# A change to a kernel

A Trainium2 kernel in raw Bass. Each change is traced through the code before it is run; then its result is given, and at the end why.

## The inputs

From the reference program:

~~~python
D_MODEL = 1024
BATCH = 1
SEQ = 512
DEPTH = 2
DEC_BATCH = 8
DEC_SEQ = 4
PAST_LEN = 2048
PAGE_SIZE = 128
HEAD_DIM = 64
N_Q_HEADS = 12
N_KV_HEADS = 4
GQA_GROUP = N_Q_HEADS // N_KV_HEADS
WINDOW = 128
Q_BLOCK = WINDOW
ROPE_THETA = 10000.0
CONV_CH = N_Q_HEADS * HEAD_DIM
CONV_W = 3
N_MEM = 256
N_X_HEADS = 4
X_DIM = N_X_HEADS * HEAD_DIM
D_FF = 4 * D_MODEL
N_MIXERS = 2
N_ATT_LAYERS = (DEPTH + 1) // 2
N_CONV_LAYERS = DEPTH // 2
ATT_IN = N_Q_HEADS * HEAD_DIM + 2 * N_KV_HEADS * HEAD_DIM + X_DIM
CONV_IN = 3 * CONV_CH + X_DIM
MIX_OUT = CONV_CH + X_DIM
EPS = 1e-6
NEG = -1e30
kernel_name = "hybrid_swa_sink_shortconv_memxattn_step"
_drawn_inputs = setup_inputs
def setup_inputs(seed: int = 0) -> dict:
    key = jax.random.key(seed)
    ks = jax.random.split(key, 24)
    f32 = jnp.float32
    def nrm(k, shape, scale=1.0):
        return jax.random.normal(k, shape, f32) * scale
    def gain(k, shape):
        return 1.0 + 0.05 * jax.random.normal(k, shape, f32)
    return {
        "x_prompt": nrm(ks[0], (BATCH, SEQ, D_MODEL)),
        "x_sample": nrm(ks[1], (DEC_BATCH, DEC_SEQ, D_MODEL)),
        "mem_prompt": nrm(ks[2], (BATCH, N_MEM, D_MODEL)),
        "cache_swa_k": nrm(ks[3], (N_ATT_LAYERS, DEC_BATCH, WINDOW, N_KV_HEADS, HEAD_DIM)),
        "cache_swa_v": nrm(ks[4], (N_ATT_LAYERS, DEC_BATCH, WINDOW, N_KV_HEADS, HEAD_DIM)),
        "state_conv": nrm(ks[5], (N_CONV_LAYERS, DEC_BATCH, CONV_W - 1, CONV_CH)),
        "cache_mem_k": nrm(ks[6], (DEPTH, DEC_BATCH, N_MEM, N_X_HEADS, HEAD_DIM)),
        "cache_mem_v": nrm(ks[7], (DEPTH, DEC_BATCH, N_MEM, N_X_HEADS, HEAD_DIM)),
        "norm_mix": gain(ks[8], (DEPTH, D_MODEL)),
        "w_in_att": nrm(ks[9], (N_ATT_LAYERS, D_MODEL, ATT_IN), D_MODEL ** -0.5),
        "q_norm_att": gain(ks[10], (N_ATT_LAYERS, HEAD_DIM)),
        "k_norm_att": gain(ks[11], (N_ATT_LAYERS, HEAD_DIM)),
        "sinks": nrm(ks[12], (N_ATT_LAYERS, N_Q_HEADS), 0.5),
        "w_in_conv": nrm(ks[13], (N_CONV_LAYERS, D_MODEL, CONV_IN), D_MODEL ** -0.5),
        "conv_w": nrm(ks[14], (N_CONV_LAYERS, CONV_W, CONV_CH), CONV_W ** -0.5),
        "norm_mem": gain(ks[15], (DEPTH, D_MODEL)),
        "w_mem_kv": nrm(ks[16], (DEPTH, D_MODEL, 2 * X_DIM), D_MODEL ** -0.5),
        "q_norm_x": gain(ks[17], (DEPTH, HEAD_DIM)),
        "k_norm_x": gain(ks[18], (DEPTH, HEAD_DIM)),
        "w_out": nrm(ks[19], (DEPTH, MIX_OUT, D_MODEL), MIX_OUT ** -0.5),
        "norm_mlp": gain(ks[20], (DEPTH, D_MODEL)),
        "w_up": nrm(ks[21], (DEPTH, D_MODEL, D_FF), D_MODEL ** -0.5),
        "w_down": nrm(ks[22], (DEPTH, D_FF, D_MODEL), D_FF ** -0.5),
    }
def setup_inputs(seed=0):
    import zlib
    import numpy as np
    out = dict(_drawn_inputs(seed))
    spreads = {}
    factors = {'q_norm_att': 5.609, 'sinks': 8.0, 'q_norm_x': 8.0}
    for name, (base, spread) in spreads.items():
        noise = np.random.default_rng([zlib.crc32(name.encode()), seed]).standard_normal(out[name].shape)
        drawn = base * np.exp(spread * noise) if base else spread * noise
        out[name] = __import__('jax').numpy.asarray(drawn.astype(out[name].dtype))
    for name, factor in factors.items():
        out[name] = (out[name] * factor).astype(out[name].dtype)
    return out
~~~

## The kernel

This version passes the check below. Parts that the changes do not touch are left out, as marked.

~~~python
from contextlib import ExitStack
import numpy as np
import concourse.bass as bass
from concourse import mybir
D = 1024
SEQ = 512
SB, ST = 8, 4
NS = SB * ST
NT = SEQ + NS
HALF = NT // 2
KC = D // 128
NMEM = 256
HD = 64
NQH, NKV, NXH = 12, 4, 4
GRP = NQH // NKV
CONVC = NQH * HD // 128
# ... lines 17 to 19 left out
QROW = 32
PAST = 2048
EPS = 1e-6
NEG = -1e30
SCALE = HD ** -0.5
DUO = 256
Q_MEM, Q_ATT, Q_OUT0 = 0, 2, 5
# ... lines 27 to 32 left out
C_HG = C_G + 48
C_CW = C_HG + 6
C_SINK = C_CW + 18
C_SROW = C_SINK + 12
C_IDENT = C_SROW + 4
# ... lines 38 to 42 left out
C_ST = C_BLK + 2 * SB
C_EPS = C_ST + 96
C_ZERO = C_EPS + 1
C_N = C_ZERO + 1
def build_kernel(nc, xT, memT, wst, cst, rope, swakT, swav, xkT, xv, yT, o_kp, o_vp, o_cp, o_mk, o_mv,
# ... lines 48 to 51 left out
    def place(name, shape, dt=f32, at=None):
        size = int(np.prod(shape[1:])) * 4
        where = base[0] if at is None else at
        if at is None:
            base[0] += (size + 31) // 32 * 32
            assert base[0] <= nc.sbuf_usable_end, (name, base[0], nc.sbuf_usable_end)
        return nc.alloc_sbuf_tensor_at(name, shape, dt, offset=where), where
    X, _ = place("x_res", [128, KC, NT])
    act_hl, at_act = [], []
    for i in range(2):
        hi, where = place(f"act{i}_hi", [128, KC, NT], f32r)
        lo, _ = place(f"act{i}_lo", [128, KC, NT], f32r)
        act_hl.append((hi, lo))
        at_act.append(where)
    z0, _ = place("z0", [128, 12, NT], at=at_act[1])
    sm1, _ = place("sm1", [128, 6, 260], at=at_act[1] + 12 * NT * 4)
    z1, _ = place("z1", [128, 2, NT], at=at_act[0])
    at_v = at_act[0] + 2 * NT * 4
    vconv, _ = place("vconv", [128, 2, SEQ + 8], at=at_v)
    at_s = at_v + 2 * (SEQ + 8) * 4
    sconv, _ = place("sconv", [128, CONVC, SB, ST + 2], at=at_s)
    oconv, _ = place("oconv", [128, CONVC, NT], at=at_s + CONVC * SB * (ST + 2) * 4)
    qpad1, _ = place("qpad1", [128, 2, SB, QROW], at=at_s + CONVC * (SB * (ST + 2) + NT) * 4)
    Zs = [z0, z1]
    NORM_TO = [0, 1, 1, 0]
    stage, _ = place("w_stage", [128, 2, KC, DUO])
    w_hi, at_whi = place("w_hi", [128, 2, KC, DUO], f32r)
    w_lo, at_wlo = place("w_lo", [128, 2, KC, DUO], f32r)
    wf_hl = [place(f"wf{i}", [128, 8, KC // 2, 128], f32r, at=w)[0] for i, w in enumerate((at_whi, at_wlo))]
    rstd, at_rstd = place("rstd", [128, NT])
    ptx, _ = place("ptx", [128, 2, 256], at=at_rstd)
    psq, at_psq = place("psq", [128, NT])
    pacc, _ = place("pacc", [128, NT])
    msq, at_msq = place("msq", [128, KC, NMEM])
    wsum, _ = place("w_sum", [128, 4, KC // 2, 128], at=at_msq)
    sm0, _ = place("sm0", [128, 6, 260], at=at_psq)
    sm2, _ = place("sm2", [128, 6, 260], at=at_psq + 6 * 260 * 4)
    sm = [sm0, sm1, sm2]
    tmp, at_tmp = place("tmp", [128, 6, NT])
    qs, _ = place("qs", [128, 2, SB, QROW], at=at_tmp)
# ... lines 92 to 97 stand in the diff
    vp, at_vp = place("vp", [128, 4, NKV * HD])
    vn, _ = place("vn", [128, NKV * HD])
    xrows = [place(f"xrows{l}", [128, 2, NXH * HD], at=at_tmp + b * NT * 4)[0] for l, b in enumerate((4, 1))]
    ocross, _ = place("ocross", [128, 2, NT], at=at_vp)
    kt, at_kt = place("kt", [128, 2, SB, 132])
    memx, _ = place("memx", [128, KC, NMEM], at=at_kt)
    vb, at_vb = place("vb", [128, SB, NKV * HD])
    at_x2 = (at_vp + 31) // 32 * 32
    XF_SIZE = (KC // 2) * HALF * 4
    xf_hl = [[place(f"xf{l}_{i}", [128, 4, KC // 2, HALF], f32r, at=at_act[1 - l] + i * KC * NT * 4)[0] for i in range(2)]
             for l in range(2)]
    xf2_hl = [place(f"xf2_{i}", [128, 3, KC // 2, HALF], f32r, at=at_x2 + 3 * XF_SIZE * i)[0] for i in range(2)]
    kxs = [place(f"kx{i}", [128, 2, 4, NMEM], at=w)[0] for i, w in enumerate((at_kt, at_vb))]
    vxs = [place(f"vx{i}", [128, 2, 4, NXH * HD], at=w)[0] for i, w in enumerate((at_kt, at_vb))]
    pt, at_pt = place("pt", [128, 2, 2, 768])
    cs, _ = place("cs", [128, 2, NT], at=at_pt)
    st, _ = place("st", [128, 3, 3, 6])
    mst, _ = place("mst", [128, 4])
    kst, _ = place("kst", [128, 2, 3, NXH])
    tails, _ = place("tails", [128, CONVC, 2])
    stails, _ = place("stails", [128, CONVC, SB, 2])
    with ExitStack() as ctx:
        def sem(name):
            return ctx.enter_context(nc.semaphore(name))
        zps = [ctx.enter_context(nc.psum_tensor(f"zps{i}", [128, 2, 512], f32)) for i in range(2)]
        tps = ctx.enter_context(nc.psum_tensor("tps", [128, 2, 512], f32))
# ... lines 124 to 137 stand in the diff
        n_sq, n_ms, n_sd, n_out = (sem("n_" + s) for s in ("sq", "ms", "sd", "out"))
        r_sw, r_out = [sem(f"r_sw{i}") for i in range(2)], sem("r_out")
        v_t, v_out = sem("v_t"), sem("v_out")
        ch = sem("dve_chain")
        u_sq, u_hi, u_lo = sem("u_sq"), sem("u_hi"), sem("u_lo")
        w_sum12, w_sum34, w_sum1, w_sum2 = sem("w_sum12"), sem("w_sum34"), sem("w_sum1"), sem("w_sum2")
        w_hi_a11, w_hi_s12, w_hi_s34 = (sem("w_hi_" + s) for s in ("a11", "s12", "s34"))
        w_lo_a11, w_lo_s12, w_lo_s34 = (sem("w_lo_" + s) for s in ("a11", "s12", "s34"))
        x_raw, x_his, x_los = sem("x_raw"), sem("x_his"), sem("x_los")
        x_sq, x_add = sem("x_sq"), sem("x_add")
        prod = {i: sem(f"prod_{i}") for i in (1, 2, 5, 6, 7)}
        t1_out, u2_out, u5_out = sem("t1_out"), sem("u2_out"), sem("u5_out")
        c11_out, c12_out, c22_out, h2_out, u_relu = (sem(s) for s in ("c11_out", "c12_out", "c22_out", "h2_out", "u_relu"))
        y_mul, u_sq2 = sem("y_mul"), sem("u_sq2")
        g_s, g_max, g_exp, g_r, g_p, g_pv, g_t, g_pt, g_o, g_ohi, g_olo = (
            sem("g_" + s) for s in ("s", "max", "exp", "r", "p", "pv", "t", "pt", "o", "ohi", "olo"))
        qp_rdy, kt_new = sem("qp_rdy"), sem("kt_new")
        c_o, c_tail, c_read, c_hi, c_lo = (sem("c_" + s) for s in ("o", "tail", "read", "hi", "lo"))
        b_out, kp_out, win_out, vn_out, stored = (sem(s) for s in ("b_out", "kp_out", "win_out", "vn_out", "stored"))
        z_half, y_half = sem("z_half"), sem("y_half")
        y_out, st_rdy = sem("y_out"), sem("st_rdy")
# ... lines 159 to 165 stand in the diff
            return con[a:b, C_HG + i:C_HG + i + 1]
        def tap(j, c):
            return con[:, C_CW + 6 * j + c:C_CW + 6 * j + c + 1]
        def halves(ap2d):
            return ap2d.rearrange("p (h t) -> p h t", h=2)
        def zp(slot, n=HALF):
            return zps[slot][:, :, 0:n]
        def full(eng, q, p):
            eng.wait_ge(z_full[p % 2], q * 2 + (p // 2 + 1))
        def taken(eng, q, p):
            eng.wait_ge(z_free[p % 2], q * 2 + (p // 2 + 1))
# ... lines 177 to 220 left out
            return q0 + i // 4, i % 4
        def key_raw(tb):
            return tmp[:, 4, tb * 256:(tb + 1) * 256]
        def key_sq(tb):
# ... lines 225 to 232 stand in the diff
        GR += [("swa", 3, 0), ("sx", 0, 0), ("swa", 3, 1)] + [("xp", 0, hf) for hf in range(4)]
        G_L1 = len(GR)
        GR += [("sx", 1, 0)] + [("xp", 1, hf) for hf in range(4)]
        NGR = len(GR)
# ... lines 237 to 243 left out
        def first_sink(j):
            kind, a, b = GR[j]
            return {"swa": 6 * b, "ss": NQH}.get(kind)
# ... lines 247 to 249 left out
        def scaled(j, p):
            done = [scaled_by(i, u) for i in range(j) for u in range(2 * pairs(i))] + [scaled_by(j, u) for u in range(2 * p + 2)]
# ... lines 252 to 325 left out
        def slot(j):
            return j % 3 if j < G_L1 else j % 2 * 2
        L1 = range(G_L1, len(GR))
        EARLY = 3
# ... lines 330 to 339 stand in the diff
                        sp.wait_ge(w_los[d], q)
                        sp.dma_start(stage[:, d].rearrange("p k n -> p (k n)"),
                                     wst.rearrange("a p k n -> (a p) (k n)")[bass.ds(q * 256 + d * 128, 128), :]
                                     ).then_inc(w_in[d], 16)
            weights(1, Q_ATT + 2)
            for l in range(2):
                sp.wait_ge(mk_out, 4)
                sp.dma_start(o_mk[l].rearrange("(c f) d n -> (f d) c n", f=2), memk[:, l, :, :]).then_inc(stored, 16)
                for p in (2, 3):
                    taken(sp, Q_MEM + l, p)
                sp.dma_start(o_mv[l], memv[:, l, :, :]).then_inc(stored, 16)
            sp.wait_ge(ld["vb"], 16)
            sp.dma_start(o_vs.rearrange("b s d -> s b d"), vb[ST:128, :, :]).then_inc(win_out, 16)
            weights(Q_ATT + 2, Q_OUT0 + 1)
            sp.wait_ge(r_out, 2)
            sp.dma_start(o_kp, z0[:, 0:2, SEQ - 128:SEQ]).then_inc(kp_out, 16)
            sp.wait_ge(kt_new, 2)
            sp.dma_start(o_ks, kt[:, :, :, ST:132]).then_inc(win_out, 16)
# ... lines 358 to 362 left out
        def _(pe):
# ... lines 364 to 367 left out
            def panel(q, p, hi, lo, c0=0, c1=NT, ready=None, order=range(KC), between=None):
                d, slot, w = p // 2, p % 2, (p % 2) * 128
                if p % 2 == 0:
                    pe.wait_ge(w_los[d], q + 1)
                pe.wait_ge(z_free[slot], q * 2 + p // 2)
                parts = 2 if c1 - c0 > 512 else 1
                n = (c1 - c0) // parts
                for j, k in enumerate(order):
                    if ready is not None:
                        pe.wait_ge(*ready(j))
                    for i, (w_, r_) in enumerate(((w_hi, hi), (w_hi, lo), (w_lo, hi))):
                        for h in range(parts):
                            mm = pe.matmul(zps[slot][:, h, 0:n], w_[:, d, k, w:w + 128],
                                           r_[:, k, c0 + h * n:c0 + (h + 1) * n],
                                           start=(j == 0 and i == 0), stop=(j == KC - 1 and i == 2))
                    if j == KC - 1:
                        mm.then_inc(z_full[slot], 1)
                    if between is not None:
                        between(j, mm)
# ... lines 387 to 396 stand in the diff
                for h in range(parts):
                    mm = pe.matmul(tps[:, h, 0:w], ones, pacc[:, h * w:(h + 1) * w], start=True, stop=True)
                mm.then_inc(s_full, 1)
                tfree[0] = (s_sd, n)
            def headsum(n):
                pe.wait_ge(n_sq, n + 1)
                take(tfree)
                for h in range(2):
# ... lines 405 to 434 stand in the diff
                tb = m % 2
                pe.wait_ge(k_n, m + 1)
                if m >= 2:
                    pe.wait_ge(mk_out, m - 1)
                for c in range(2):
                    mm = pe.transpose(ops[:, tb, c * 128:(c + 1) * 128], key_normed(tb)[:, c * 128:(c + 1) * 128], ident)
                mm.then_inc(k_t, 1)
                ofree[0] = (mk_out, m + 1)
# ... lines 443 to 449 left out
            def score_pair(j, p):
# ... lines 451 to 461 left out
                if kind == "swa":
                    pe.wait_ge(r_out, 5 if j == 0 else 8)
                    for hf in range(2):
                        r = slice(64 * hf, 64 * hf + 64)
                        mm = pe.matmul(score_cols(j, p, hf), z0[r, 2 + b * 3 + p, a * 128:(a + 1) * 128],
                                       z0[r, b, max(a - 1, 0) * 128:(a + 1) * 128], start=True, stop=True)
                if kind == "xp":
                    pe.wait_ge(n_out, N_QX[a] + 2)
                    pe.wait_ge(mk_out, 4)
                    for hf in range(2):
                        r, t = slice(64 * hf, 64 * hf + 64), b % 2 * 2 + p
                        mm = pe.matmul(score_cols(j, p, hf), Zs[a][r, (8 if a == 0 else 0) + b // 2, t * 128:(t + 1) * 128],
                                       memk[r, a, b // 2, :], start=True, stop=True)
                if kind == "ss":
                    pe.wait_ge(kt_new, 2)
                    pe.wait_ge(qp_rdy, 1)
                    for hf in range(2):
                        for i in range(4):
                            mm = pe.matmul(score_cols(j, p, hf)[32 * i:32 * i + 32, :], qs[:, p, 4 * hf + i, :],
                                           kt[:, p, 4 * hf + i, :], start=True, stop=True)
                if kind == "sx":
                    pe.wait_ge(qp_rdy, 2 + a)
                    for hb in range(2):
                        pe.wait_ge(ld[f"kx{hb}"], 16 * (a + 1))
                        for hp in range(2):
                            for i in range(4):
                                mm = pe.matmul(score_cols(j, p, hb)[32 * i:32 * i + 32, :], (qpad0, qpad1)[a][:, hp, 4 * hb + i, :],
# ... lines 489 to 492 left out
            def turn_pair(j, p):
# ... lines 494 to 506 left out
                for i in range(2):
                    u = 2 * p + i
                    for t in range(width(j) // 128):
                        mm = pe.transpose(bank[:, t * 256 + i * 128:t * 256 + (i + 1) * 128], sm[slot(j)][:, u, t * 128:(t + 1) * 128], ident)
# ... lines 511 to 608 left out
            def panel_by_halves(q, p, hi, lo):
                d, slot, w = p // 2, p % 2, (p % 2) * 128
                pe.wait_ge(z_free[slot], q * 2 + p // 2)
                for h in range(2):
                    for k in range(KC):
                        for i, (w_, r_) in enumerate(((w_hi, hi), (w_hi, lo), (w_lo, hi))):
                            mm = pe.matmul(zps[slot][:, h, 0:HALF], w_[:, d, k, w:w + 128], r_[:, k, h * HALF:(h + 1) * HALF],
                                           start=(k == 0 and i == 0), stop=(k == KC - 1 and i == 2))
                    mm.then_inc((z_half, z_full[slot])[h], 1)
            def product(i, bank, l, begin, fresh, done, n=0):
                fw, fx = PRODUCTS[i]
                fw = fw[n % 2] if i == 1 else fw
                for a in range(KC // 2):
                    if fresh:
                        pe.wait_ge(x_los, 24 * l + 6 * a + X_STEP[i])
                    for j, (pw, px) in enumerate(((0, 0), (0, 1), (1, 0))):
                        mm = pe.matmul(bank, wf_hl[pw][:, fw, a, :], x_form(l, px, fx, a)[:, 0, :], start=(begin and a == 0 and j == 0),
# ... lines 626 to 660 left out
            def mlp_group(q, l, u0, early=False, fresh=False, stat=None):
# ... lines 662 to 680 left out
                for m in range(8):
                    if m == 0:
                        pe.wait_ge(z_free[1], q * 2 + 3)
                    if m == 7:
                        panel_by_halves(q + (2 + m // 4), m % 4, *act_hl[l])
                    else:
                        panel(q + (2 + m // 4), m % 4, *act_hl[l], ready=(lambda k: (u_lo, u0 * 2 + (k + 1))) if m == 0 else None)
            def mlp(q0, l, stat):
                mlp_group(q0, l, 16 * l, early=l == 0, fresh=True, stat=stat)
                with nc.Fori(1, GROUPS, engines=[mybir.EngineType.PE], hint_back_edge=True) as g:
# ... lines 691 to 707 stand in the diff
                    headsum(i - 1)
                if i == 10:
                    for p in range(pairs(0)):
# ... lines 711 to 716 left out
            def chunk_read(k, mm):
                if k < EARLY:
                    mm.then_inc(c_read, 1)
            for i in range(20):
                panel(Q_CONV + i // 4, i % 4, *act_hl[1], ready=normed(2) if i == 0 else None,
# ... lines 722 to 741 left out
        def _(dve):
            chained = [0]
            def link(ins):
                chained[0] += 1
                ins.then_inc(ch, 1)
                dve.wait_ge(ch, chained[0])
            def split_lo(q, d):
                dve.wait_ge(w_his[d], q + 1)
                dve.tensor_tensor(w_lo[:, d], stage[:, d], w_hi[:, d].bitcast(f32), ALU.subtract).then_inc(w_los[d], 1)
# ... lines 751 to 785 left out
            def take_scaled(q, p, out, cols=NT):
                full(dve, q, p)
                if cols > 512:
                    ins = dve.tensor_tensor(halves(out), zp(p % 2), halves(rstd[:, :]), ALU.mult)
                else:
                    ins = dve.tensor_tensor(out, zps[p % 2][:, 0, 0:cols], rstd[:, 0:cols], ALU.mult)
# ... lines 792 to 796 left out
            def head_norm(n):
# ... lines 798 to 800 left out
                link(dve.reciprocal(tmp[:, 3, :], tmp[:, 2, :]))
                if n != N_QX[0] + 1:
                    head_norm_out(n)
            def head_norm_out(n):
                src = norm_src(n)
                dve.scalar_tensor_tensor(out=src, in0=src, scalar=hgain(norm_gain(n)), in1=tmp[:, 3, :],
                                         op0=ALU.mult, op1=ALU.mult).then_inc(n_out, 1)
            def key_sums(m):
                dve.wait_ge(k_sq, m + 1)
                dve.tensor_reduce(kst[:, m % 2, 0, :], by_head(key_sq(m % 2)), mybir.AxisListType.X, ALU.add).then_inc(k_ms, 1)
            def key_norm(m):
                dve.wait_ge(k_sd, m + 1)
                dve.reciprocal(kst[:, m % 2, 2, :], kst[:, m % 2, 1, :]).then_inc(k_r, 1)
                dve.wait_ge(k_r, m + 1)
                if m >= 2:
# ... lines 816 to 826 stand in the diff
                dve.scalar_tensor_tensor(out=lo[:, k, :], in0=X[:, k, :], scalar=gain(norm, k),
                                         in1=hi[:, k, :].bitcast(f32), op0=ALU.mult, op1=ALU.subtract).then_inc(a_los, 1)
            def residual(q, m):
                p = m % 4
                full(dve, q + m // 4, p)
                dve.wait_ge(z_free[p % 2], (q + m // 4) * 2 + p // 2)
                dve.tensor_tensor(halves(X[:, m, :]), zp(p % 2), halves(X[:, m, :]), ALU.add).then_inc(z_free[p % 2], 1)
            def scaled_residual(q, m):
                p = m % 4
                full(dve, q + m // 4, p)
                dve.tensor_tensor(halves(tmp[:, 0, :]), zp(p % 2), halves(rstd[:, :]), ALU.mult).then_inc(y_mul, 1)
                return p
            def max_pair(j, p):
                kind, w, b = GR[j][0], width(j), slot(j)
                if 0 < j < G_L1:
                    dve.wait_ge(g_s, PAIR0[j] + p + 1)
                elif p == 0:
# ... lines 844 to 850 left out
                for hf in range(2):
# ... lines 852 to 858 left out
                    first = 3.0e38 if n0 is None else nsink[:, n0 + u:n0 + u + 1]
# ... lines 860 to 866 left out
            def scale(j):
# ... lines 868 to 873 left out
            def product_lo(n):
# ... lines 875 to 878 left out
                for dst, src in product_parts(n):
                    ins = dve.tensor_tensor(dst(lo, 0), src, dst(hi, 0).bitcast(f32), ALU.subtract)
# ... lines 881 to 927 left out
            def add_square(l, k):
# ... lines 929 to 931 left out
                ins = dve.tensor_tensor(pacc[:, :], pacc[:, :], (psq, rstd)[k % 2][:, :], ALU.add).then_inc(x_add, 1)
# ... lines 933 to 996 left out
            def mlp_group(q, l, u0, y0, stat=None, then=None, more=True, last=False):
# ... lines 998 to 1030 left out
                for m in range(8):
# ... lines 1032 to 1045 left out
                    dve.tensor_tensor(X[:, m, :], tmp[:, 0, :], X[:, m, :], ALU.add).then_inc(z_free[p % 2], 1)
                    dve.wait_ge(z_free[p % 2], (q + (2 + m // 4)) * 2 + (p // 2 + 1))
                    if then:
                        norm_lo(then[0], m, then[1])
# ... lines 1050 to 1055 left out
            def memory_lo(l, k):
                cols = slice(l * NMEM, (l + 1) * NMEM)
                dve.wait_ge(m_hi, KC * l + k + 1)
                dve.scalar_tensor_tensor(out=act_hl[1][1][:, k, cols], in0=memx[:, k, :], scalar=gain(4 + l, k),
# ... lines 1060 to 1100 stand in the diff
                if i == 0:
                    inv_rms(2, NT)
                take_scaled(q, p, z0[:, i, :])
                if 0 < i < 10:
# ... lines 1105 to 1171 left out
        def _(act):
            sd_free = [None]
            def copy(out, in_, **kw):
                return act.activation(out, in_, ACT.Copy, **kw)
            def split_hi(q, d, first=False):
                act.wait_ge(w_in[d], q * 16 + 16)
                if not first:
                    act.wait_ge(z_full[1], q * 2 + (d - 1))
                copy(w_hi[:, d], stage[:, d]).then_inc(w_his[d], 1)
# ... lines 1181 to 1183 left out
            def root(src, dst, mean_of, sem_in, n, sem_out, free):
                act.wait_ge(sem_in, n)
                if sd_free[0]:
                    act.wait_ge(*sd_free[0])
                act.activation(dst, src, ACT.Sqrt, bias=eps, scale=1.0 / mean_of).then_inc(sem_out, 1)
                sd_free[0] = free
# ... lines 1190 to 1200 left out
            def norm_hi(n, k, norm):
                copy(act_hl[NORM_TO[n]][0][:, k, :], X[:, k, :], scale=gain(norm, k)).then_inc(a_his, 1)
# ... lines 1203 to 1358 left out
            def mlp_group(q, l, u0, early=False, stat=False, then=None, last=False, more=True):
# ... lines 1360 to 1402 left out
                for m in range(8):
# ... lines 1404 to 1417 left out
                    elif last:
                        for h in range(2):
                            c = slice(h * HALF, (h + 1) * HALF)
                            act.wait_ge(y_half, 1 + h)
                            act.dma_start(yT[:, m, c], X[:, m, c]).then_inc(y_out, 16)
# ... lines 1423 to 1428 left out
            def memory_hi(l, k):
                copy(act_hl[1][0][:, k, l * NMEM:(l + 1) * NMEM], memx[:, k, :], scale=gain(4 + l, k)).then_inc(m_hi, 1)
            act.dma_start(con[:, 0:C_IDENT], cst[:, 0:C_IDENT]).then_inc(ld["con"], 16)
# ... lines 1432 to 1435 left out
                for to in range(0, 128, 32):
                    act.dma_start(tmp[to:to + 32, 4 + r % 2, :], z0[to ^ 32:(to ^ 32) + 32, r, :]).then_inc(r_sw[r % 2], 16)
            def take_memory(l, p):
                tb, q = p % 2, Q_MEM + l
# ... lines 1440 to 1452 stand in the diff
                    act.activation(key_sq(p), key_raw(p), ACT.Square).then_inc(k_sq, 1)
            def root_keys(m):
                act.wait_ge(k_ms, m + 1)
                act.activation(kst[:, m % 2, 1, :], kst[:, m % 2, 0, :], ACT.Sqrt, bias=eps, scale=1.0 / HD).then_inc(k_sd, 1)
            def keys_out(m):
                l, tb = m // 2, m % 2
# ... lines 1459 to 1518 stand in the diff
                if 1 <= i <= 10:
                    root_heads(i - 1)
                if 2 <= i <= 9:
                    swapped(i - 2)
# ... lines 1523 to 1571 left out
        def _(pool):
            n_chain = [0]
            def link(ins):
                n_chain[0] += 1
# ... lines 1576 to 1582 stand in the diff
                    x = src[:, k, 0:cols]
                    if k == 0:
                        link(pool.tensor_tensor(pacc[:, 0:cols], x, x, ALU.mult))
                        continue
                    link(pool.tensor_tensor(psq[:, 0:cols], x, x, ALU.mult))
                    ins = pool.tensor_tensor(pacc[:, 0:cols], pacc[:, 0:cols], psq[:, 0:cols], ALU.add)
# ... lines 1589 to 1595 stand in the diff
                    ins = pool.tensor_copy(dst[r, h // 2, :, h * 4:h * 4 + 4],
                                           src(h // 2)[r, SEQ:NT].rearrange("p (b t) -> p b t", b=SB))
                ins.then_inc(qp_rdy, 1)
            def scale(j):
                kind, a, b = GR[j]
                at, w = slot(j), width(j)
                pool.wait_ge(g_r, j + 1)
                for u in range(2 * pairs(j)):
                    if scaled_by(j, u) == "dve":
                        continue
                    ins = pool.tensor_scalar(sm[at][:, u, 0:w], sm[at][:, u, 0:w], st[:, at, 2, u:u + 1], None, ALU.mult)
                    if kind != "ss":
                        ins.then_inc(g_p, 1)
                if kind == "ss":
                    link(ins)
                    for u in range(2 * pairs(j)):
                        own = sm[at][:, u, 128:132].unsqueeze(1).broadcast_to([128, SB, ST])
# ... lines 1613 to 1625 stand in the diff
                    pool.wait_ge(n_ms, N_QX[0] + 2)
                    pool.memset(qs[:, :, :, :], 0.0)
                    link(pool.memset(qpad0[:, :, :, :], 0.0))
                pool.wait_ge(r_sw[r % 2], 64 * (r // 2 + 1))
                z, other = z0[:, r, :], tmp[:, 4 + r % 2, :]
                pool.tensor_tensor(z, z, cs[:, 0, :], ALU.mult)
                link(pool.tensor_tensor(other, other, cs[:, 1, :], ALU.mult))
                pool.tensor_tensor(z, z, other, ALU.add).then_inc(r_out, 1)
            pool.wait_ge(r_out, 8)
            pool.wait_ge(ld["kt"], 16)
            for hp in range(2):
                pool.tensor_copy(kt[:, hp, :, 128:132], z0[:, hp, SEQ:NT].rearrange("p (b t) -> p b t", b=SB)).then_inc(kt_new, 1)
            pool.wait_ge(kt_new, 2)
            for c in range(6):
                for hf in range(2):
                    r, at = slice(64 * hf, 64 * hf + 64), (hf * GRP + c % GRP) * ST
# ... lines 1642 to 1710 left out
    wst = np.concatenate([duos(p) for p in parts], axis=0)
    assert wst.shape[0] == 2 * QUADS
    con = np.zeros((128, C_N), np.float32)
# ... lines 1714 to 1733 left out
    for half in range(2):
# ... lines 1735 to 1737 left out
    half = HD // 2
# ... lines 1739 to 1742 left out
    rope = np.stack([np.tile(cos, (4, 1)), np.concatenate([-sin, sin, -sin, sin])], axis=1).astype(np.float32)
# ... lines 1744 to 1775 left out
    cs = r["o_cs"].transpose(2, 3, 1, 0).reshape(1, SB, 2, cc)
    return tuple(np.ascontiguousarray(a) for a in
                 (y[:SEQ].reshape(1, SEQ, D), y[SEQ:].reshape(SB, ST, D), kp, vp, cp, mk, mv, ks, vs, cs))
~~~

## The check

Each version is built for the chip and then run in the instruction-level simulator with its race detector on. The run must end, and the outputs must be finite and agree with the reference within bounds. A version can fail by a data race, a semaphore race, a deadlock, NaN or inf, wrong values, a read of memory that it has not written, or a refusal by the build. The simulator fills memory that was never written with NaN and refuses most reads of bytes that still belong to an earlier tile.

## Change 1, to the kernel above

~~~diff
--- before.py
+++ after.py
@@ -92,6 +92,8 @@
     qpad0, _ = place("qpad0", [128, 2, SB, QROW], at=at_tmp + 2 * SB * QROW * 4)
     pts, _ = place("pts", [128, 2, 4 * 128], at=at_tmp + 4 * SB * QROW * 4)
     con, _ = place("con", [128, C_N])
+    one, _ = place("one", [128, 1])
+    eps_t, _ = place("eps_t", [128, 1])
     nsink, _ = place("nsink", [128, 16])
     memk, _ = place("memk", [128, 2, 2, NMEM])
     memv, _ = place("memv", [128, 2, 2, NXH * HD])
@@ -124,14 +126,14 @@
         ops = ctx.enter_context(nc.psum_tensor("ops", [128, 2, 512], f32))
         w_in = [sem(f"w_in{d}") for d in range(2)]
         w_his = [sem(f"w_his{d}") for d in range(2)]
-        w_his_half, w_los_half = sem("w_his_half"), sem("w_los_half")
+        w_his_part, w_los_part, w_his_half, w_los_half = (sem(s) for s in ("w_his_part", "w_los_part", "w_his_half", "w_los_half"))
+        zeroed, one_rdy = sem("zeroed"), sem("one_rdy")
         w_los = [sem(f"w_los{d}") for d in range(2)]
         z_full = [sem(f"z_full{s}") for s in range(2)]
         z_free = [sem(f"z_free{s}") for s in range(2)]
-        ld = {n: sem("ld_" + n) for n in ("con", "con2", "mem0", "mem1", "x", "x1", "rope", "kt", "vb", "kx0", "kx1", "vx0", "vx1")}
+        ld = {n: sem("ld_" + n) for n in ("con", "con2", "mem0", "mem1", "mem2", "mem3", "w0", "w1", "w2", "x", "x1", "rope", "kt", "vb", "kx0", "kx1", "vx0", "vx1")}
         m_hi, m_sq, m_los = sem("m_hi"), sem("m_sq"), [sem(f"m_lo{l}") for l in range(2)]
         k_sq, k_ms, k_sd, k_r, k_n, k_t, mk_out = (sem(s) for s in ("k_sq", "k_ms", "k_sd", "k_r", "k_n", "k_t", "mk_out"))
-        m_sum, x0_sq, x0_add = sem("m_sum"), sem("x0_sq"), sem("x0_add")
         a_his, a_los = sem("a_his"), sem("a_los")
         sq_acc, pool_ch = sem("sq_acc"), sem("pool_chain")
         s_full, s_sd, s_rstd = sem("s_full"), sem("s_sd"), sem("s_rstd")
@@ -159,7 +161,7 @@
         ident = con[:, C_IDENT:C_IDENT + 128]
         ones = con[:, C_ONES:C_ONES + 128]
         headones = con[:, C_HEAD:C_HEAD + 128]
-        eps = con[:, C_EPS:C_EPS + 1]
+        eps = eps_t[:, 0:1]
         def gain(norm, k):
             return con[:, C_G + 8 * norm + k:C_G + 8 * norm + k + 1]
         def hgain(i, a=0, b=128):
@@ -225,8 +227,6 @@
             return tmp[:, tb, 0:256]
         def key_normed(tb):
             return tmp[:, 5, tb * 256:(tb + 1) * 256]
-        X0_STEP = {3: (0, 1, 2), 4: (3, 4), 5: (5, 6), 6: (7,)}
-        M1_STEP = {0: (0, 1), 1: (2, 3, 4), 2: (5, 6, 7)}
         def by_head(ap2d):
             return ap2d.rearrange("p (h d) -> p h d", h=NXH)
         GR = [("swa", 0, 0), ("swa", 0, 1), ("ss", 0, 0)] + [("swa", blk, hp) for blk in (1, 2) for hp in range(2)]
@@ -330,10 +330,11 @@
         block = ctx.enter_context(nc.Block())
         @block.sync
         def _(sp):
-            for i in range(2):
-                sp.dma_start(memx[:, 4 * i:4 * i + 4, :], memT[:, 4 * i:4 * i + 4, :]).then_inc(ld[f"mem{i}"], 16)
-            for d in range(2):
-                sp.dma_start(stage[:, d], wst[d]).then_inc(w_in[d], 16)
+            for i in range(4):
+                c = slice(2 * i, 2 * i + 2)
+                sp.dma_start(memx[:, c, :], memT[:, c, :]).then_inc(ld[f"mem{i}"], 16)
+                sp.dma_start(stage[:, 0, c], wst[0, :, c]).then_inc(ld[f"w{i}"] if i < 3 else w_in[0], 16)
+            sp.dma_start(stage[:, 1], wst[1]).then_inc(w_in[1], 16)
             def weights(q0, q1):
                 with sp.Fori(q0, q1) as q:
                     for d in range(2):
@@ -387,10 +388,8 @@
             def colsum(n, cols):
                 if n in (3, 5):
                     pe.wait_ge(x_add, 7 * (n // 5 + 1))
-                elif n == 2:
-                    pe.wait_ge(x0_add, KC - 1)
                 else:
-                    pe.wait_ge(sq_acc, 1)
+                    pe.wait_ge(sq_acc, n // 2)
                 take(tfree)
                 parts = 2 if cols > 512 else 1
                 w = cols // parts
@@ -405,30 +404,46 @@
                     mm = pe.matmul(tps[:, h, 0:HALF], headones, tmp[:, n % 2, h * HALF:(h + 1) * HALF], start=True, stop=True)
                 mm.then_inc(n_ms, 1)
                 tfree[0] = (n_sd, n + 1)
+            def memory_products(l, p, k):
+                d, tb = p // 2, p % 2
+                c = l * NMEM + tb * 128
+                for i, (w_, r_) in enumerate(((w_hi, 0), (w_hi, 1), (w_lo, 0))):
+                    mm = pe.matmul(zps[tb][:, d, 0:256], act_hl[1][r_][:, k, c:c + 128], w_[:, d, k, :],
+                                   start=(k == 0 and i == 0), stop=(k == KC - 1 and i == 2))
+                if k == KC - 1:
+                    mm.then_inc(z_full[tb], 1)
+            def first_panels():
+                for i in range(4):
+                    pe.wait_ge(m_los[0], 2 * i + 2)
+                    if i < 3:
+                        pe.wait_ge(w_los_part, i + 1)
+                    else:
+                        pe.wait_ge(w_los[0], 1)
+                    for p in range(2):
+                        for k in (2 * i, 2 * i + 1):
+                            memory_products(0, p, k)
             def memory_panel(l, p):
-                d, tb, slot, q = p // 2, p % 2, p % 2, Q_MEM + l
-                if p % 2 == 0 and (l, p) != (0, 0):
+                d, tb, q = p // 2, p % 2, Q_MEM + l
+                halved = (l, p) in ((0, 2), (1, 0))
+                if halved:
+                    pe.wait_ge(w_los_half, l + 1)
+                elif p % 2 == 0:
                     pe.wait_ge(w_los[d], q + 1)
-                if (l, p) not in ((0, 0), (0, 1)):
-                    pe.wait_ge(z_free[slot], q * 2 + p // 2)
-                c = l * NMEM + tb * 128
+                if l == 1:
+                    pe.wait_ge(z_free[tb], d + 1)
                 for k in range(KC):
-                    if (l, p) == (0, 0) and k == KC - 2:
-                        memory_sums()
-                    if (l, p) == (0, 0) and k == 0:
-                        pe.wait_ge(w_los_half, 1)
-                    if (l, p) == (0, 0) and k == KC // 2:
-                        pe.wait_ge(w_los[0], 1)
-                    if p == 0:
+                    if halved and k == KC // 2:
+                        pe.wait_ge(w_los[d], q + 1)
+                    if (l, p) == (1, 0):
                         pe.wait_ge(m_los[l], k + 1)
-                    for i, (w_, r_) in enumerate(((w_hi, 0), (w_hi, 1), (w_lo, 0))):
-                        mm = pe.matmul(zps[slot][:, 0, 0:256], act_hl[1][r_][:, k, c:c + 128], w_[:, d, k, :],
-                                       start=(k == 0 and i == 0), stop=(k == KC - 1 and i == 2))
-                mm.then_inc(z_full[slot], 1)
+                    memory_products(l, p, k)
             def memory_sums():
-                pe.wait_ge(m_sum, 3)
+                pe.wait_ge(one_rdy, 1)
+                pe.wait_ge(m_sq, KC)
                 for tb in range(2):
-                    mm = pe.matmul(tps[:, tb, 0:1], msq[:, 0, tb * 128:(tb + 1) * 128], ones[:, 0:1], start=True, stop=True)
+                    for k in range(KC):
+                        mm = pe.matmul(tps[:, tb, 0:1], msq[:, k, tb * 128:(tb + 1) * 128], one[:, :],
+                                       start=(k == 0), stop=(k == KC - 1))
                 mm.then_inc(s_full, 1)
                 tfree[0] = (s_sd, 1)
             def turn_keys(m):
@@ -691,17 +706,18 @@
                     mlp_group(g * 4 + q0, l, g * 4 + 16 * l)
             def normed(n):
                 return lambda k: (a_los, 4 * n + k + 1)
+            first_panels()
+            memory_sums()
+            for l, p in ((0, 2), (0, 3), (1, 0), (1, 1), (1, 2)):
+                memory_panel(l, p)
             pe.wait_ge(ld["con2"], 16)
-            for l in range(2):
-                for p in range(4):
-                    memory_panel(l, p)
-                    if p == 3:
-                        turn_keys(2 * l)
-                    if (l, p) == (1, 0):
-                        turn_keys(1)
+            turn_keys(0)
+            turn_keys(1)
+            memory_panel(1, 3)
             for i in range(12):
                 panel(Q_ATT + i // 4, i % 4, *act_hl[0], ready=normed(0) if i == 0 else None)
                 if i == 0:
+                    turn_keys(2)
                     turn_keys(3)
                     colsum(2, NT)
                 if 1 <= i <= 10:
@@ -816,11 +832,6 @@
                     dve.wait_ge(k_t, m - 1)
                 dve.tensor_tensor(by_head(key_normed(m % 2)), by_head(key_raw(m % 2)),
                                   kst[:, m % 2, 2, :].unsqueeze(2).broadcast_to([128, NXH, HD]), ALU.mult).then_inc(k_n, 1)
-            def add_x0(k):
-                dve.wait_ge(x0_sq, k + 1)
-                if k > 1:
-                    dve.wait_ge(x0_add, k - 1)
-                dve.tensor_tensor(pacc[:, :], pacc[:, :], (psq, rstd)[k % 2][:, :], ALU.add).then_inc(x0_add, 1)
             def norm_lo(n, k, norm):
                 dve.wait_ge(a_his, 4 * n + k + 1)
                 hi, lo = act_hl[NORM_TO[n]]
@@ -1060,41 +1071,44 @@
                                          in1=act_hl[1][0][:, k, cols].bitcast(f32), op0=ALU.mult,
                                          op1=ALU.subtract).then_inc(m_los[l], 1)
             dve.wait_ge(ld["con"], 16)
-            dve.wait_ge(ld["mem0"], 16)
+            for i in range(4):
+                c = slice(2 * i, 2 * i + 2)
+                dve.wait_ge(ld[f"mem{i}"], 16)
+                for k in (2 * i, 2 * i + 1):
+                    memory_lo(0, k)
+                if i < 3:
+                    dve.wait_ge(w_his_part, i + 1)
+                else:
+                    dve.wait_ge(w_his[0], 1)
+                dve.tensor_tensor(w_lo[:, 0, c], stage[:, 0, c], w_hi[:, 0, c].bitcast(f32), ALU.subtract).then_inc(
+                    w_los_part if i < 3 else w_los[0], 1)
+            def split_lo_halves(q, d):
+                for half, made, n, done in ((0, w_his_half, q + 1, w_los_half), (1, w_his[d], q + 1, w_los[d])):
+                    c = slice(half * 4, half * 4 + 4)
+                    dve.wait_ge(made, n)
+                    dve.tensor_tensor(w_lo[:, d, c], stage[:, d, c], w_hi[:, d, c].bitcast(f32), ALU.subtract).then_inc(done, 1)
+            split_lo_halves(0, 1)
+            link(dve.tensor_scalar(nsink[:, :], con[:, C_SINK:C_SINK + 16], -1.0, None, ALU.mult))
             for k in range(KC):
-                memory_lo(0, k)
-            for half, made, done in ((0, w_his_half, w_los_half), (1, w_his[0], w_los[0])):
-                dve.wait_ge(made, 1)
-                c = slice(half * 4, half * 4 + 4)
-                dve.tensor_tensor(w_lo[:, 0, c], stage[:, 0, c], w_hi[:, 0, c].bitcast(f32), ALU.subtract).then_inc(done, 1)
-            link(dve.tensor_scalar(nsink[:, :], con[:, C_SINK:C_SINK + 16], -1.0, None, ALU.mult))
-            for i, n in enumerate((4, 2, 1)):
-                if i == 0:
-                    dve.wait_ge(m_sq, KC)
-                else:
-                    dve.wait_ge(m_sum, i)
-                dve.tensor_tensor(msq[:, 0:n, :], msq[:, 0:n, :], msq[:, n:2 * n, :], ALU.add).then_inc(m_sum, 1)
-            split_lo(0, 1)
+                memory_lo(1, k)
             dve.wait_ge(s_sd, 1)
             dve.reciprocal(mst[:, 2:4], mst[:, 0:2]).then_inc(s_rstd, 1)
-            for l in range(2):
-                for p in range(4):
-                    q = Q_MEM + l
-                    for k in X0_STEP.get(4 * l + p - 1, ()):
-                        if k:
-                            add_x0(k)
-                    if p in (1, 2):
-                        key_sums(2 * l + p - 1)
-                    for k in M1_STEP.get(4 * l + p, ()):
-                        memory_lo(1, k)
-                    if p == 1:
-                        key_norm(2 * l)
-                    norm_lo(0, 4 * l + p, 0)
-                    if p == 2:
-                        key_norm(2 * l + 1)
-                    if p % 2 == 1:
-                        split_lo(q + 1, p // 2)
-            dve.wait_ge(ld["rope"], 16)
+            split_lo_halves(1, 0)
+            for m in range(2):
+                key_sums(m)
+            split_lo(1, 1)
+            for m in range(2):
+                key_norm(m)
+            for k in range(4):
+                norm_lo(0, k, 0)
+            split_lo(2, 0)
+            for m in (2, 3):
+                key_sums(m)
+            for k in range(4, KC):
+                norm_lo(0, k, 0)
+            for m in (2, 3):
+                key_norm(m)
+            split_lo(2, 1)
             dve.wait_ge(ld["con2"], 16)
             for i in range(12):
                 q, p = Q_ATT + i // 4, i % 4
@@ -1440,13 +1454,11 @@
                 full(act, q, p)
                 act.wait_ge(s_rstd, 1)
                 if p >= 2:
-                    copy(memv[:, l, tb, :], zps[tb][:, 0, 0:256], scale=mst[:, 2 + tb:3 + tb]).then_inc(z_free[tb], 1)
+                    copy(memv[:, l, tb, :], zps[tb][:, p // 2, 0:256], scale=mst[:, 2 + tb:3 + tb]).then_inc(z_free[tb], 1)
                     return
                 if l:
                     act.wait_ge(k_n, tb + 1)
-                copy(key_raw(tb), zps[tb][:, 0, 0:256], scale=mst[:, 2 + tb:3 + tb]).then_inc(z_free[tb], 1)
-                if p == 0:
-                    square_key(l, p)
+                copy(key_raw(tb), zps[tb][:, p // 2, 0:256], scale=mst[:, 2 + tb:3 + tb]).then_inc(z_free[tb], 1)
             def square_key(l, p):
                 if p < 2:
                     taken(act, Q_MEM + l, p)
@@ -1459,60 +1471,68 @@
                 act.wait_ge(k_t, m + 1)
                 copy(memk[:, l, :, tb * 128:(tb + 1) * 128], ops[:, tb, 0:256].rearrange("p (c n) -> p c n", c=2),
                      scale=hgain(4 + l)).then_inc(mk_out, 1)
-            def square_x0(k):
-                if k >= 3:
-                    act.wait_ge(x0_add, k - 2)
-                act.activation((pacc if k == 0 else (psq, rstd)[k % 2])[:, :], X[:, k, :], ACT.Square).then_inc(x0_sq, 1)
+            act.wait_ge(zeroed, 2)
+            act.activation(tails[:, 0, :], tails[:, 0, :], ACT.Sqrt)
             act.wait_ge(ld["con"], 16)
-            act.wait_ge(ld["mem0"], 16)
+            for i in range(4):
+                c = slice(2 * i, 2 * i + 2)
+                act.wait_ge(ld[f"mem{i}"], 16)
+                for k in (2 * i, 2 * i + 1):
+                    memory_hi(0, k)
+                if i < 3:
+                    act.wait_ge(ld[f"w{i}"], 16)
+                else:
+                    act.wait_ge(w_in[0], 16)
+                copy(w_hi[:, 0, c], stage[:, 0, c]).then_inc(w_his_part if i < 3 else w_his[0], 1)
+            act.wait_ge(w_in[1], 16)
+            copy(w_hi[:, 1, 0:4], stage[:, 1, 0:4]).then_inc(w_his_half, 1)
+            copy(w_hi[:, 1, 4:8], stage[:, 1, 4:8]).then_inc(w_his[1], 1)
+            act.dma_start(X[:, 0:4, :], xT[:, 0:4, :]).then_inc(ld["x"], 16)
+            act.dma_start(con[:, C_IDENT:C_N], cst[:, C_IDENT:C_N]).then_inc(ld["con2"], 16)
             for k in range(4):
-                memory_hi(0, k)
-            act.wait_ge(ld["mem1"], 16)
-            act.dma_start(con[:, C_IDENT:C_N], cst[:, C_IDENT:C_N]).then_inc(ld["con2"], 16)
+                memory_hi(1, k)
+            act.dma_start(X[:, 4:8, :], xT[:, 4:8, :]).then_inc(ld["x1"], 16)
             for k in range(4, KC):
-                memory_hi(0, k)
-            act.wait_ge(w_in[0], 16)
+                memory_hi(1, k)
+            root(tps[:, :, 0:1], mst[:, 0:2].unsqueeze(2), D, s_full, 1, s_sd, (s_rstd, 1))
+            act.wait_ge(w_in[0], 32)
+            act.wait_ge(z_full[1], 1)
             copy(w_hi[:, 0, 0:4], stage[:, 0, 0:4]).then_inc(w_his_half, 1)
+            take_memory(0, 0)
+            take_memory(0, 1)
             copy(w_hi[:, 0, 4:8], stage[:, 0, 4:8]).then_inc(w_his[0], 1)
-            for k in range(KC):
-                act.activation(msq[:, k, :], memx[:, k, :], ACT.Square).then_inc(m_sq, 1)
-            act.dma_start(X[:, 0:4, :], xT[:, 0:4, :]).then_inc(ld["x"], 16)
-            act.dma_start(X[:, 4:8, :], xT[:, 4:8, :]).then_inc(ld["x1"], 16)
-            act.wait_ge(ld["con2"], 16)
-            split_hi(0, 1, first=True)
-            root(tps[:, :, 0:1], mst[:, 0:2].unsqueeze(2), D, s_full, 1, s_sd, (s_rstd, 1))
-            for k in range(2):
-                memory_hi(1, k)
-            for l in range(2):
-                for p in range(4):
-                    for k in M1_STEP.get(4 * l + p, ()) if p else ():
-                        memory_hi(1, k)
-                    if l == 1 and p < 2:
-                        keys_out(p)
-                    if p == 1:
-                        root_keys(2 * l)
-                    if (l, p) == (0, 0):
-                        take_memory(l, p)
-                    if p == 0:
-                        act.wait_ge(ld[("x", "x1")[l]], 16)
-                    norm_hi(0, 4 * l + p, 0)
-                    if (l, p) == (0, 0):
-                        act.dma_start(cs[:, :, :], rope).then_inc(ld["rope"], 16)
-                    if (l, p) != (0, 0):
-                        take_memory(l, p)
-                    if p == 2:
-                        root_keys(2 * l + 1)
-                    if p % 2 == 1:
-                        split_hi(Q_MEM + l + 1, p // 2)
-                        square_key(l, p)
-                    for k in X0_STEP.get(4 * l + p, ()):
-                        square_x0(k)
+            square_key(0, 0)
+            square_key(0, 1)
+            split_hi(1, 1)
+            root_keys(0)
+            root_keys(1)
+            take_memory(0, 2)
+            take_memory(0, 3)
+            act.wait_ge(ld["x"], 16)
+            for k in range(4):
+                norm_hi(0, k, 0)
+            take_memory(1, 0)
+            square_key(1, 0)
+            split_hi(2, 0)
+            take_memory(1, 1)
+            square_key(1, 1)
+            act.wait_ge(ld["x1"], 16)
+            for k in range(4, KC):
+                norm_hi(0, k, 0)
+            keys_out(0)
+            keys_out(1)
+            root_keys(2)
+            root_keys(3)
+            take_memory(1, 2)
+            take_memory(1, 3)
+            split_hi(2, 1)
             for i in range(12):
                 if i:
                     split_next(Q_ATT + i // 4, i % 4)
                 if i < 2:
                     keys_out(2 + i)
                 if i == 0:
+                    act.dma_start(cs[:, :, :], rope).then_inc(ld["rope"], 16)
                     root_tokens(2, NT)
                 if i < 10:
                     square(i)
@@ -1576,7 +1596,7 @@
                 ins.then_inc(pool_ch, 1)
                 pool.wait_ge(pool_ch, n_chain[0])
             def sum_squares(n, src, cols, before):
-                if n > 1:
+                if n > 2:
                     pool.wait_ge(s_full, n - 1)
                 for k in range(KC):
                     before(k)
@@ -1589,7 +1609,7 @@
                     if k < KC - 1:
                         link(ins)
                 ins.then_inc(sq_acc, 1)
-                pool.wait_ge(sq_acc, 1)
+                pool.wait_ge(sq_acc, n // 2)
             def spread_queries(src, dst):
                 for h in range(4):
                     r = slice(64 * (h % 2), 64 * (h % 2) + 64)
@@ -1613,13 +1633,20 @@
                         blk = con[:, C_BLK + u % 2 * SB:C_BLK + (u % 2 + 1) * SB].unsqueeze(2).broadcast_to([128, SB, ST])
                         pool.tensor_tensor(sm[at][:, u, 160:192].rearrange("p (b t) -> p b t", b=SB), own, blk,
                                            ALU.mult).then_inc(g_p, 1)
-            pool.wait_ge(ld["x1"], 16)
-            pool.dma_start(vb[:, :, :], swav).then_inc(ld["vb"], 16)
+            pool.memset(tails[:, 0, :], 0.0).then_inc(zeroed, 1)
+            pool.memset(eps_t[:, :], EPS).then_inc(zeroed, 1)
+            pool.memset(one[:, :], 1.0).then_inc(one_rdy, 1)
+            for k in range(KC):
+                if k % 2 == 0:
+                    pool.wait_ge(ld[f"mem{k // 2}"], 16)
+                pool.tensor_tensor(msq[:, k, :], memx[:, k, :], memx[:, k, :], ALU.mult).then_inc(m_sq, 1)
+            sum_squares(2, X, NT, lambda k: pool.wait_ge(ld[("x", "x1")[k // 4]], 16))
             for l in range(2):
                 pool.wait_ge(m_los[l], KC)
             pool.wait_ge(m_hi, 16)
             pool.wait_ge(m_sq, KC)
             pool.dma_start(kt[:, :, :, 0:128], swakT).then_inc(ld["kt"], 16)
+            pool.dma_start(vb[:, :, :], swav).then_inc(ld["vb"], 16)
             pool.wait_ge(ld["rope"], 16)
             for r in range(8):
                 if r == 7:
~~~

### Trace

1. Diff in order.
 - Places `one`, `eps_t` ([128,1] each). Adds `w_his_part`, `w_los_part`, `zeroed`, `one_rdy` and `ld` names mem2, mem3, w0, w1, w2; drops `m_sum`, `x0_sq`, `x0_add`. `eps` now views `eps_t`.
 - SP loads `memx` and `stage[:,0]` in four two-k chunks.
 - `colsum(2)` and `colsum(4)` wait `sq_acc` at `n // 2`.
 - PE: `first_panels` interleaves (0,0),(0,1); panels use bank `d` of `zps[tb]`; `memory_sums` accumulates eight k against `one`; key transposes move.
 - DVE: new order of splits, `memory_lo`, key work and `norm_lo`; `add_x0` and the rope wait go.
 - ACT: warm-up Sqrt on `tails`, new order, rope load at i=0.
 - Pool: memsets, `msq`, `sum_squares(2)`, then `kt` and `vb` loads.

2. Space and names. Each new tile pads to 32 bytes, 64 in all; `C_N` is partly left out, so no total is formed. Net semaphores +6, against the 256 on the core, of which some are reserved. `eps_t` is written by `pool.memset(eps_t[:, :], EPS)`; ACT waits `zeroed >= 2` before its first instruction that reads anything. `one` is covered by `pe.wait_ge(one_rdy, 1)`.

3. First weights. Chunks 0..2 raise `w0..w2`, chunk 3 raises `w_in[0]` to 16. Shapes: `stage[:, 0, c]` and `wst[0, :, c]` are both [128,2,256]. Can SP's q=1 reload overtake a reader? It waits `w_los[0] >= 1`, raised only by DVE's fourth part, which follows `w_his[0] >= 1` from ACT's fourth copy. Parts 0..2 have their own waits in `w_his_part`, and both queues are strict FIFO. `w_in[0]` then goes 16, 32 by ordered DMAs, so no wait is ambiguous.

4. `first_panels`. Trip i=0 needs `m_los[0] >= 2`, `w_los_part >= 1`; i=1: 4 and 2; i=3: 8 and `w_los[0] >= 1`. DVE produces `memory_lo` for 2i, 2i+1, then part i, the same order. Groups p=0 and p=1 are open together: do their starts clear each other? They write `zps[0]` bank 0 and `zps[1]` bank 0, and `first_mm` clears only its own bank.

5. PSUM reuse. (0,2) and (0,3) write bank 1 with no `z_free` wait; nothing used those banks before. ACT meanwhile reads bank 0, a different bank. (1,0) waits `z_free[0] >= 1`, given by take (0,0); (1,2) waits 2, given by take (0,2); likewise slot 1. Reads use `zps[tb][:, p // 2, 0:256]`, matching `d`. `z_full[0]` runs 1,2,3,4 for (0,0),(0,2),(1,0),(1,2), and `full` asks q*2+p//2+1 = 1,2,3,4. The first attention panel needs `z_free[0] >= 4`, all four takes.

6. Half splits. ACT raises `w_his_half` to 1 for (q0,d1) and 2 for (q1,d0); DVE asks `q + 1` = 1, then 2. PE asks `w_los_half >= l + 1` for (0,2) and (1,0), then `w_los[1] >= 1` and `w_los[0] >= 2` at k=4. Overwriting `w_hi[:,0]` for q=1 waits `z_full[1] >= 1`; PE finishes (0,0) before (0,1), so both are done. `split_hi(1,1)` asks 2, (2,0) asks 3, (2,1) asks 4: (0,3), (1,1), (1,3).

7. `memory_sums`. Pool writes `msq[:, k]` after `ld[mem{k//2}]`; PE waits `m_sq >= 8`. Output is `tps[:, tb, 0:1]`, one bank per tb, start at k=0 and stop at k=7. The eight-term accumulation replaces the DVE tree. `s_full` becomes 1; ACT's `root` follows, DVE reciprocates, and `mst[:,2:4]` is read behind `s_rstd >= 1`.

8. Could the new order deadlock? ACT reaches `root` after issuing x, con2, x1 and `memory_hi(1,*)`; PE needs only Pool's squares and `one` there. DVE reaches `s_sd` after `memory_lo(1,*)`, all fed earlier by ACT. ACT then copies the half, takes (0,0),(0,1), squares keys and waits (0,3), needing `w_los[1] >= 1`, already made. `root_keys(0)` needs `key_sums(0)`, placed before DVE's `split_lo(1,1)`. `take_memory(1,0)` needs `k_n >= 1`; `key_norm(0)` precedes `norm_lo` on DVE. No cycle in this stretch.

9. Middle stretch. ACT `split_hi(2,0)` needs `z_full[1] >= 3` from (1,1), which waits `z_free[1] >= 1`: met. `keys_out(0)` needs `turn_keys(0)`, behind (1,2) and con2; (1,2) needs `w_los[1] >= 2` from `split_lo(1,1)`. DVE then does `split_lo(2,0)`, `key_sums(2..3)`, fed by squares before `norm_hi(4..7)`. `key_norm(2)` needs `k_sd >= 3` and `k_t >= 1`. PE (1,3) needs `z_free[1] >= 2`, take (0,3). All arrive.

10. Last part. Panel i=0 needs `w_los[0] >= 3` and `a_los` 1..8. Then `turn_keys(2)` needs `k_n >= 3`, `mk_out >= 1`; `turn_keys(3)` needs 4 and 2. ACT's `keys_out(2)` at i=0 waits for that transpose, with nothing in panel 0 depending on it. Key buffers: `key_raw(tb)` is rewritten behind `k_n`, `key_normed` behind `k_t >= m-1`. ACT squares heads into `tmp[:,0/1]` after `root_keys(3)` saw `k_ms >= 4`; the swaps into `tmp[:,4/5]` start at i=2, after `keys_out(3)` saw `k_t >= 4`.

11. Token squares. `sum_squares(2)` skips `s_full`, but `psq` and `pacc` have no earlier user now that the X squares are gone. k≥1 products and adds are linked, except the last add, which raises `sq_acc` to 1. `colsum(2)` asks 1, and for n=4 both sides ask 2. The n=4 call is left out. `sm0`/`sm2` overlap `psq`, `pacc`, `msq`; ACT passes `s_full` in `root_tokens(2, NT)` before score work.

12. Removed waits. Is ACT's con2 still guarded? `eps` no longer lies in `con`; its gains lie below `C_IDENT`; later reads follow `k_t`, and PE waited con2. DVE dropped rope; Pool, the printed reader of `cs`, keeps its wait, and results pass through `r_out`. `kt` overlays `memx` (8192 bytes of 8448): Pool waits `m_los` both 8, `m_hi` 16, `m_sq` 8. `vb` starts beyond `memx`. `z0` overlays `act_hl[1]`; its first write waits for panel 0's `z_full`, behind all memory panels on PE.

13. Warm-up. `tails[:, 0, :]` is zeroed and awaited, so Sqrt reads 0.0 and yields 0.0. Later `tails` writers are left out, far behind this.

14. Weighing. No fault was found. The riskiest access is the unguarded write of (0,2) into bank 1 of `zps[0]` beside ACT's read of bank 0; `zps[tb][:, d, 0:256]` keeps them in separate banks and `pe.wait_ge(z_free[tb], d + 1)` guards reuse. A pass is forecast, with residual risk in unseen users of `sq_acc` and `tails`.

Verdict before the run: it passes the check (chance of passing: 84 in 100).

### Result

The version passed the check. It also gave the right result on a Trainium2 chip.

## Why change 1 passed

A near version read memory that it had not written, or went out of bounds:

~~~text
RuntimeError: Attempt to read data for sbuf tensor con_78 (id: 35) accessed memory that's uninitialized
~~~

From that version to this one:

~~~diff
--- before.py
+++ after.py
@@ -94,4 +94,5 @@
     con, _ = place("con", [128, C_N])
     one, _ = place("one", [128, 1])
+    eps_t, _ = place("eps_t", [128, 1])
     nsink, _ = place("nsink", [128, 16])
     memk, _ = place("memk", [128, 2, 2, NMEM])
@@ -161,5 +162,5 @@
         ones = con[:, C_ONES:C_ONES + 128]
         headones = con[:, C_HEAD:C_HEAD + 128]
-        eps = con[:, C_EPS:C_EPS + 1]
+        eps = eps_t[:, 0:1]
         def gain(norm, k):
             return con[:, C_G + 8 * norm + k:C_G + 8 * norm + k + 1]
@@ -1471,5 +1472,5 @@
                 copy(memk[:, l, :, tb * 128:(tb + 1) * 128], ops[:, tb, 0:256].rearrange("p (c n) -> p c n", c=2),
                      scale=hgain(4 + l)).then_inc(mk_out, 1)
-            act.wait_ge(zeroed, 1)
+            act.wait_ge(zeroed, 2)
             act.activation(tails[:, 0, :], tails[:, 0, :], ACT.Sqrt)
             act.wait_ge(ld["con"], 16)
@@ -1634,4 +1635,5 @@
                                            ALU.mult).then_inc(g_p, 1)
             pool.memset(tails[:, 0, :], 0.0).then_inc(zeroed, 1)
+            pool.memset(eps_t[:, :], EPS).then_inc(zeroed, 1)
             pool.memset(one[:, :], 1.0).then_inc(one_rdy, 1)
             for k in range(KC):
~~~

The easiest place to break is ACT's first `root(tps[:, :, 0:1], ...)`, whose Sqrt takes `bias=eps`. The change removes `act.wait_ge(ld["con2"], 16)`, which stood ahead of that call. ACT now only issues the `con[:, C_IDENT:C_N]` load; issuing is not landing. A DMA's bytes are certain only at its full semaphore count (skill page on DMA).

What keeps it right is `eps = eps_t[:, 0:1]`, with `pool.memset(eps_t[:, :], EPS).then_inc(zeroed, 1)` and `act.wait_ge(zeroed, 2)` at the head of ACT's new sequence. Both memsets must have completed before that wait passes.

The near version differs only in these lines: `eps` was `con[:, C_EPS:C_EPS + 1]` and ACT waited for `zeroed` at 1. Its run stopped on uninitialized `con_78`. The message names the tensor, not the instruction; the reader is likely that first `root`. The constants between `C_IDENT` and `C_BLK` are partly left out, but the message fits `C_EPS` lying in the late part.

The other early reads of `con` stay inside the first load: `gain`, and `C_SINK:C_SINK + 16`, which ends at `C_IDENT`. `memory_sums` uses `one` behind `one_rdy`, so it no longer needs `ones` from `con`.

The trace in hindsight. Step 12 decided it: with the con2 wait gone, "`eps` no longer lies in `con`"; step 2 gave the `zeroed >= 2` wait. Step 14 ranked the bank 1 write of panel (0,2) as riskier, though the near version broke at `eps`. Step 2 is false in "before its first instruction that reads anything": ACT's printed `act.dma_start(con[:, 0:C_IDENT], cst[:, 0:C_IDENT])` comes earlier and reads `cst`; the wait does precede every read of `eps_t`. The swap order in step 10, the n=4 call in step 11 and the later `tails` writers in step 13 rest partly on left-out lines. The pass settles the doubts about `sq_acc` and `tails` for the simulator, and the chip gave the right result too.

To carry over. When a reordering drops a wait on a load, list every operand that load fills, small bias constants included, and find for each early reader either a remaining wait or a separately written and awaited copy.
